# A change to a kernel

A Trainium2 kernel in raw Bass. Each change is traced through the code before it is run; then its result is given, and at the end why.

## The inputs

From the reference program:

~~~python
D_MODEL = 1024
BATCH = 1
SEQ = 256
DEPTH = 4
DEC_BATCH = 8
DEC_SEQ = 1
PAST_LEN = 256
PAGE_SIZE = 128
N_MIXERS = 3
N_RET_LAYERS = (DEPTH + 2) // 3
N_POOL_LAYERS = (DEPTH + 1) // 3
N_ATT_LAYERS = DEPTH // 3
RET_HEADS = 4
RET_DK = D_MODEL // RET_HEADS
RET_DV = 2 * D_MODEL // RET_HEADS
RET_CHUNK = 128
RET_IN = 2 * RET_HEADS * RET_DK + 2 * RET_HEADS * RET_DV
POOL_WINDOWS = (2, 4, 8, 16)
POOL_GROUPS = len(POOL_WINDOWS)
POOL_GW = D_MODEL // POOL_GROUPS
POOL_PREV = max(POOL_WINDOWS) - 1
ATT_GROUPS = ((128, 1), (512, 4), (2048, 16))
ATT_HEADS = 16
ATT_DH = D_MODEL // ATT_HEADS
ATT_IN = len(ATT_GROUPS) * 3 * ATT_HEADS * ATT_DH
FFN_HIDDEN = ((8 * D_MODEL + 3 * 256 - 1) // (3 * 256)) * 256
NORM_EPS = 1e-6
GN_EPS = 1e-5
NEG_INF = -1e30
kernel_name = 'hybrid_retention_pool_dilated_decoder_step'
_drawn_inputs = setup_inputs
def setup_inputs(seed: int = 0) -> dict:
    key = jax.random.key(seed)
    ks = jax.random.split(key, 16)
    d = D_MODEL
    def nrm(k, shape, scale=1.0):
        return jax.random.normal(k, shape, jnp.float32) * scale
    wb = [min(w, PAST_LEN) for (w, _) in ATT_GROUPS]
    return {
        'x_prompt': nrm(ks[0], (BATCH, SEQ, d)),
        'x_sample': nrm(ks[1], (DEC_BATCH, DEC_SEQ, d)),
        'state_ret': nrm(ks[2], (N_RET_LAYERS, DEC_BATCH, RET_HEADS, RET_DK, RET_DV)),
        'state_pool': nrm(ks[3], (N_POOL_LAYERS, DEC_BATCH, POOL_PREV, d)),
        'cache_kv_g0': nrm(ks[4], (N_ATT_LAYERS, DEC_BATCH, wb[0], 2, ATT_HEADS, ATT_DH)),
        'cache_kv_g1': nrm(ks[5], (N_ATT_LAYERS, DEC_BATCH, wb[1], 2, ATT_HEADS, ATT_DH)),
        'cache_kv_g2': nrm(ks[6], (N_ATT_LAYERS, DEC_BATCH, wb[2], 2, ATT_HEADS, ATT_DH)),
        'norm_gains': 1.0 + nrm(ks[7], (DEPTH, 4, d), 0.05),
        'w_in_ret': nrm(ks[8], (N_RET_LAYERS, d, RET_IN), d ** -0.5),
        'w_out_ret': nrm(ks[9], (N_RET_LAYERS, RET_HEADS * RET_DV, d), (RET_HEADS * RET_DV) ** -0.5),
        'w_grp_pool': nrm(ks[10], (N_POOL_LAYERS, POOL_GROUPS, POOL_GW, POOL_GW), POOL_GW ** -0.5),
        'scale_pool': 1.0 + nrm(ks[11], (N_POOL_LAYERS, d), 0.1),
        'w_in_attn': nrm(ks[12], (N_ATT_LAYERS, d, ATT_IN), d ** -0.5),
        'w_out_attn': nrm(ks[13], (N_ATT_LAYERS, d, d), d ** -0.5),
        'w_ffn_in': nrm(ks[14], (DEPTH, d, 2 * FFN_HIDDEN), d ** -0.5),
        'w_ffn_out': nrm(ks[15], (DEPTH, FFN_HIDDEN, d), FFN_HIDDEN ** -0.5),
    }
def setup_inputs(seed=0):
    import zlib
    import numpy as np
    out = dict(_drawn_inputs(seed))
    spreads = {}
    factors = {}
    for name, (base, spread) in spreads.items():
        noise = np.random.default_rng([zlib.crc32(name.encode()), seed]).standard_normal(out[name].shape)
        drawn = base * np.exp(spread * noise) if base else spread * noise
        out[name] = __import__('jax').numpy.asarray(drawn.astype(out[name].dtype))
    for name, factor in factors.items():
        out[name] = (out[name] * factor).astype(out[name].dtype)
    return out
~~~

## The kernel

This version passes the check below. Parts that the changes do not touch are left out, as marked.

~~~python
from contextlib import ExitStack
import numpy as np
import concourse.bass as bass
from concourse import mybir
F32 = mybir.dt.float32
F32R = mybir.dt.float32r
ALU = mybir.AluOpType
ACT = mybir.ActivationFunctionType
AX = mybir.AxisListType
P = 128
D = 1024
SEQ = 256
DECB = 8
T = SEQ + DECB
KD = D // P
DEPTH = 4
FFN = 2816
KF = FFN // P
# ... lines 19 to 25 left out
UC = 256
UMAX = 8 * UC
RAW = 3
SPL = 3
FO_K = ((0, 6), (6, 11), (11, 17), (17, 22))
N_SUB = 2 * DEPTH
# ... lines 32 to 82 left out
def trunk(nc, io):
    (x_prompt, x_sample, state_ret, state_pool, cache0, cache1, cache2, gains_d, w_in_ret, w_out_ret,
     w_grp, scale_pool, w_in_attn, w_out_attn, w_ffn_in, w_ffn_out, t_base, t_ret, t_pool, t_att,
     y_prompt, y_sample, ret_p, ret_s, pool_p, pool_s, kv0_p, kv0_s, kv1_p, kv1_s, kv2_p, kv2_s) = io
# ... lines 87 to 90 left out
    where = {}
    for sub in range(N_SUB):
# ... lines 93 to 126 left out
    NU = len(units)
    size = [int(np.prod(u.shape[1:])) for u in units]
    on_pool = []
    for sub in range(N_SUB):
        end = where[sub + 1, "in"] if sub + 1 < N_SUB else NU
        whole = sub % 2 == 0 and sub // 2 % 3 == 0
        after = sub % 2 == 1 and sub // 2 % 3 == 0
        on_pool += [u % 2 == 1 or (whole and n >= 2) or (after and n < 2)
                    for n, u in enumerate(range(where[sub, "in"], end))]
    lo_count = [sum(on_pool[v] == on_pool[u] for v in range(u + 1)) for u in range(NU)]
    pair_at = {}
    npair = 0
    for sub in range(N_SUB):
# ... lines 140 to 142 left out
        elif sub // 2 % 3 == 0:
            npair += 24
        elif sub // 2 % 3 == 2:
            npair += 36
        pair_at[sub, "out"] = npair
# ... lines 148 to 153 stand in the diff
    with ctx:
        def sb(name, shape, dt=F32, stack=ctx):
            return stack.enter_context(nc.sbuf_tensor(name, shape, dt))
        def sem(name):
            return ctx.enter_context(nc.semaphore(name))
        acc = ctx.enter_context(nc.psum_tensor("acc", [P, 4, 512], F32))
        mix = ctx.enter_context(nc.psum_tensor("mix", [P, 4, 512], F32))
        raw = sb("raw", [P, RAW, UMAX])
        w_hi = sb("w_hi", [P, SPL, UMAX], F32R)
        w_lo = sb("w_lo", [P, SPL, UMAX], F32R)
        xT = sb("xT", [P, KD, T])
        y = sb("y", [P, KD, T])
        sq = sb("sq", [P, KD, T])
        g_hi = sb("g_hi", [P, KD, T], F32R)
        g_lo = sb("g_lo", [P, KD, T], F32R)
        tbase = sb("tbase", [P, 2 * P + 2])
        gains = sb("gains", [P, KD, 17])
# ... lines 171 to 176 stand in the diff
            h_hi = sb("h_hi", [P, KF, T], F32R, s)
            h_lo = sb("h_lo", [P, KF, T], F32R, s)
# ... lines 179 to 182 left out
        with ExitStack() as s:
            ro_hi = sb("ro_hi", [P, 16, T], F32R, s)
            ro_lo = sb("ro_lo", [P, 16, T], F32R, s)
# ... lines 186 to 224 left out
            rows_out = sb("rows_out", [P, 2, D], F32, s)
            srows_out = sb("srows_out", [DECB, D], F32, s)
# ... lines 227 to 236 left out
        dP, dst = sq[0:32, 6, 0:UC], sq[0:32, 7, 2 * P:2 * P + 4]
# ... lines 238 to 246 left out
        def scores_in(i):
            wide_bank = mix[:, 2:4, :] if i <= 24 else acc[:, 2 * (i % 2):2 * (i % 2) + 2, :]
            return wide_bank.rearrange("p b n -> p (b n)")
        dbias = tatt[:, 9 * P:9 * P + 2 * AH].rearrange("p (x h) -> p x h", x=2)
# ... lines 251 to 257 stand in the diff
        ao_hi_ready, ao_lo_ready = sem("ao_hi_ready"), sem("ao_lo_ready")
        stat, std_ready, rstd_ready = sem("stat"), sem("std_ready"), sem("rstd_ready")
        x_new, g_hi_ready, g_lo_ready = sem("x_new"), sem("g_hi_ready"), sem("g_lo_ready")
        x_squared, pre_summed = sem("x_squared"), sem("pre_summed")
# ... lines 262 to 296 left out
        q_staged = sem("q_staged")
        qb_done, qb_read, ds_ready, ds_turned, dmax_ready, dp_exp, dp_ready, dpt_done, dpt_ready, dpv_done, \
# ... lines 299 to 305 stand in the diff
            def cache_part(quad, kv):
                buf, landed = ((kc, kc_in), (vc, vc_in))[kv]
                cols = slice(quad * UC, (quad + 1) * UC)
                v0 = cache0[0].rearrange("b w t h e -> w b t (h e)")[:, :, kv, cols]
                sp.dma_start(buf[:, :, 0, :], v0).then_inc(landed, 16)
                v1 = cache1[0].rearrange("b (w s) t h e -> w b s t (h e)", s=4)[:, :, 0, kv, cols]
                sp.dma_start(buf[0:64, :, 1, :], v1).then_inc(landed, 16)
                v2 = cache2[0].rearrange("b (w s) t h e -> w b s t (h e)", s=16)[:, :, 0, kv, cols]
                sp.dma_start(buf[64:80, :, 1, :], v2).then_inc(landed, 16)
            for u in range(NU):
                n = u - where[ATT_SUB, "in"]
                if n in (18, 27, 36):
                    sp.wait_ge(qb_read, 8 * (n // 9 - 1))
                    cache_part(n // 9 - 1, 0)
                if n in (22, 31, 40):
                    sp.wait_ge(dpv_read, 2 * ((n - 4) // 9 - 1))
                    cache_part((n - 4) // 9 - 1, 1)
                if u >= RAW:
                    v = u - RAW
                    sp.wait_ge(lo_by_pool if on_pool[v] else lo_by_dve, lo_count[v])
# ... lines 326 to 331 stand in the diff
            def hi(u):
                if u >= NU:
                    return
                act.wait_ge(raw_landed[u % RAW], 16 * (u // RAW + 1))
                if u >= SPL:
                    act.wait_ge(unit_done, u - SPL + 1)
# ... lines 338 to 365 stand in the diff
            sqf = sq[:, :, :].rearrange("p k t -> p (k t)")
            act.dma_start(sqf[0:DECB, 0:D], x_sample.rearrange("b s d -> (b s) d")).then_inc(in_x, 16)
            act.dma_start(sqf[0:16, D:2 * D], gains_d.rearrange("l g d -> (l g) d")).then_inc(in_x, 16)
            act.dma_start(sqf[16:17, D:2 * D], scale_pool).then_inc(in_x, 16)
            hi(0)
            hi(1)
            def ret_mixer(sub):
                r = ret_subs.index(sub)
                u0 = where[sub, "in"]
                if r:
                    act.wait_ge(unit_done, u0)
# ... lines 377 to 390 left out
                def sample_out(gh, par):
                    act.wait_ge(qs_done, 8 * (gh + 1))
                    A(oT[:, par, :, SEQ:T], mix[:, 0, 0:32].rearrange("p (v b) -> p v b", v=4), ACT.Copy,
                      scale=1.0 / 16).then_inc(os_ready, 1)
                def gn_square(gh):
                    act.wait_ge(gn_cent, gh + 1)
                    A(gsq[:], oT[:, gh % 2], ACT.Square).then_inc(gn_sq, 1)
                def gn_sqrt(gh):
                    act.wait_ge(gn_var, gh + 1)
                    A(gstd[:], mix[:, 0, 0:T], ACT.Sqrt, bias=eps_gn, scale=1.0 / RDV).then_inc(gn_std, 1)
                def ro_split(gh):
                    act.wait_ge(gn_out, gh + 1)
                    h = gh % RH
                    A(ro_hi[:, 4 * h:4 * h + 4, :], oT[:, gh % 2], ACT.Copy).then_inc(ro_hi_ready, 1)
                for h in range(RH):
                    gh, par = RH * r + h, h % 2
                    ub = u0 + 6 * h
                    pb = pair_at[sub, "in"] + 6 * h
                    for s in range(6):
                        if s >= 4:
                            act.wait_ge(acc_read, pb + s + 1)
                            g2 = gT[:, par, 2 * (s - 4):2 * (s - 4) + 2, :]
# ... lines 413 to 419 stand in the diff
                            act.wait_ge(tk_done, gh + 1)
                            A(k_row, mix[0:DECB, 2, 0:RDK], ACT.Copy).then_inc(krow_ready, 1)
                            if h == 0:
                                act.wait_ge(tab_ret, 16 * (r + 1))
                            A(kz[:], mix[:, 1, :].rearrange("p (c k) -> p c k", c=2), ACT.Copy,
                              scale=zeta[:, h:h + 1]).then_inc(kz_ready, 1)
                        if h and s == 3:
                            sample_out(gh - 1, 1 - par)
                        if s == 4:
# ... lines 429 to 436 left out
                            A(k_stack[32:40, :], k_row, ACT.Copy).then_inc(k_stack_hi, 1)
# ... lines 438 to 460 left out
                uo = where[sub, "out"]
# ... lines 462 to 477 left out
            def ffn(sub):
                lay = sub // 2
                u0, uo = where[sub, "in"], where[sub, "out"]
# ... lines 481 to 487 stand in the diff
                    act.wait_ge(hid_ready, n + 1)
                    A(h_hi[:, 2 * j:2 * j + 2, :], hid[:, j % 2], ACT.Copy).then_inc(h_hi_ready, 1)
                for p in range(4):
                    for j in range(4):
                        hi(uo + 4 * p + j + 2)
                    post_square(sub, p)
                post_std(sub)
            def pool_mixer(sub):
                u0 = where[sub, "out"]
# ... lines 497 to 516 left out
            def att_mixer(sub):
# ... lines 518 to 564 left out
                def scaled(i):
                    n = 3 * P * (i % 2 + 1)
                    act.wait_ge(rl_ready, i + 1)
                    A(sc[i % 2][:, 0:n], sc[i % 2][:, 0:n], ACT.Copy, scale=rl[:, i % 2:i % 2 + 1])\
                        .then_inc(p_ready, 1)
# ... lines 570 to 574 left out
                def decode(quad, s):
# ... lines 576 to 578 left out
                    if s <= 3:
# ... lines 580 to 583 left out
                        A(qsel[:].rearrange("p b (j r) -> p (b j) r", j=8),
                          tatt[:, at:at + 16].unsqueeze(2).broadcast_to([P, 16, 16]), ACT.Copy).then_inc(qsel_ready, 1)
# ... lines 586 to 599 left out
                def ao_hi(k):
# ... lines 601 to 607 stand in the diff
                        scaled(round_at(n - 1))
# ... lines 609 to 647 left out
            for sub in range(N_SUB):
# ... lines 649 to 651 left out
                elif sub == POOL_SUB:
                    pool_mixer(sub)
                elif sub == ATT_SUB:
# ... lines 655 to 671 stand in the diff
            steps = [0]
            def mark(ins):
                steps[0] += 1
                ins.then_inc(dve_step, 1)
                return steps[0]
            def link(ins):
                dve.wait_ge(dve_step, mark(ins))
            def wide(ap, n):
                return ap.unsqueeze(1).broadcast_to([ap.shape[0], n, ap.shape[-1]])
            def lo(u):
                if u >= NU or on_pool[u]:
                    return
                dve.wait_ge(hi_split, u + 1)
                TT(w_lo[:, u % SPL, 0:size[u]], raw[:, u % RAW, 0:size[u]],
# ... lines 686 to 741 stand in the diff
                def one_key(n):
# ... lines 743 to 827 left out
                uo = where[sub, "out"]
                for p in range(4):
                    post_evac(sub, p, uo + (2, 3, 5, 7)[p])
            def ffn(sub):
                lay = sub // 2
# ... lines 833 to 839 stand in the diff
                    dve.wait_ge(unit_done, u0 + 2 * j + 2)
                    if n:
                        dve.wait_ge(hid_ready, n)
                    TT(up[:], pair_bank(p0 + 2 * j + 1), wide(rstd_pre[:], 2), ALU.mult).then_inc(acc_read, 1)
                    dve.wait_ge(acc_read, p0 + 2 * j + 2)
# ... lines 845 to 847 left out
                    TT(hid[:, j % 2], up[:], silu_gate[:, j % 2], ALU.mult).then_inc(hid_ready, 1)
# ... lines 849 to 852 left out
            def pool_mixer(sub):
                u0 = where[sub, "out"]
# ... lines 855 to 883 left out
            def att_mixer(sub):
# ... lines 885 to 936 left out
                def decode_end(q, s):
                    if s == 5:
                        dve.wait_ge(dp_exp, q + 1)
                        link(nc.vector.reciprocal(dst[:, 2:3], dst[:, 1:2]))
                        TS(dP, dP, dst[:, 2:3], None, ALU.mult).then_inc(dp_ready, 1)
                    if s >= 7:
                        t = s - 7
                        dve.wait_ge(dpv_done, 2 * q + t + 1)
                        for half in range(2):
                            a = 64 * half
                            src = mix[a:a + 64, 3, 320 + 32 * t:352 + 32 * t].rearrange("p (b h) -> p b h", h=4)
                            ins = nc.vector.tensor_copy(y[a:a + 64, 2 * q + t, SEQ:T], src[:, :, 2 * t + half])
                        ins.then_inc(dpv_read, 1)
                def ao_lo(k):
                    dve.wait_ge(ao_hi_ready, k + 1)
                    TT(g_lo[:, k, :], y[:, k, :], g_hi[:, k, :].bitcast(F32), ALU.subtract).then_inc(ao_lo_ready, 1)
                for n in range(36):
                    quad, s = n // 9, n % 9
                    if quad:
# ... lines 956 to 962 stand in the diff
                    dve.wait_ge(unit_done, u0 + n + 1)
                    if kind == 0:
                        STT(aq[:, par, g], pair_bank(p0 + n), ADH ** -0.5, wide(rstd_pre[:], 2),
                            ALU.mult, ALU.mult).then_inc(acc_read, 1)
                    else:
                        TT(ak[:, par, g] if kind == 1 else av, pair_bank(p0 + n),
                           wide(rstd_pre[:], 2), ALU.mult).then_inc(acc_read, 1)
                    if s == 7:
                        dve.wait_ge(acc_read, p0 + n)
                        if quad:
                            dve.wait_ge(qr_turned, quad)
                        nc.vector.tensor_copy(qstage.rearrange("p t (g b) -> p g t b", g=3),
                                              aq[:, par, :, :, SEQ:T]).then_inc(q_staged, 1)
# ... lines 976 to 995 left out
                for p in range(4):
# ... lines 997 to 1003 stand in the diff
                    pool_mixer(sub)
                elif sub == ATT_SUB:
                    att_mixer(sub)
# ... lines 1007 to 1012 stand in the diff
            def lo(u):
                if u >= NU or not on_pool[u]:
                    return
                pool.wait_ge(hi_split, u + 1)
                TT(w_lo[:, u % SPL, 0:size[u]], raw[:, u % RAW, 0:size[u]],
                   w_hi[:, u % SPL, 0:size[u]].bitcast(F32), ALU.subtract).then_inc(lo_by_pool, 1)
            def ret_mixer(sub):
                r = ret_subs.index(sub)
                u0 = where[sub, "in"]
                if r:
                    pool.wait_ge(unit_done, u0)
# ... lines 1024 to 1078 left out
        def _(pe):
            MM, TR = nc.tensor.matmul, nc.tensor.transpose
            def proj(u, pair, x_hi, x_lo, ks, first=True, last=True, ready=None, at=0,
                     done=True, between=()):
                between = dict(enumerate(between))
                def part_over(j, k):
                    if k == len(ks) - 1 and ready is None and between.get(j):
                        between[j]()
                pe.wait_ge(hi_split, u + 1)
                if first and pair >= 2:
                    pe.wait_ge(acc_read, pair - 1)
                order = [(t, k) for t in range(2) for k in range(len(ks))]
                if ready is not None:
                    order = [(t, k) for k in range(len(ks)) for t in range(2)]
                for t, k in order:
                    if ready is not None and t == 0:
                        ready(ks[k])
                    o = (at + k) * UC + t * P
                    out, wh = acc[:, 2 * (pair % 2) + t, 0:T], w_hi[:, u % SPL, o:o + P]
                    MM(out, wh, x_hi[:, ks[k], :], start=first and k == 0, stop=False)
                    MM(out, wh, x_lo[:, ks[k], :], start=False, stop=False)
                    part_over(t, k)
                pe.wait_ge(lo_by_pool if on_pool[u] else lo_by_dve, lo_count[u])
                for t, k in order:
                    o = (at + k) * UC + t * P
                    ins = MM(acc[:, 2 * (pair % 2) + t, 0:T], w_lo[:, u % SPL, o:o + P], x_hi[:, ks[k], :],
                             start=False, stop=last and k == len(ks) - 1)
                    if t == 0:
# ... lines 1107 to 1116 stand in the diff
                        pe.wait_ge(*wait)
# ... lines 1118 to 1127 stand in the diff
            pe.wait_ge(in_tab, 16)
            pe.wait_ge(in_x, 64)
            for k in range(KD):
# ... lines 1131 to 1137 left out
            def ret_mixer(sub):
                r = ret_subs.index(sub)
                u0 = where[sub, "in"]
# ... lines 1141 to 1169 left out
                def gn_variance(gh):
                    pe.wait_ge(gn_cent, gh + 1)
                    column_sums([(gsq[:, 0, :], (gn_sum2, gh + 1)), (gsq[:, 1, :], None)], gn_var)
                for h in range(RH):
                    gh, par = RH * r + h, h % 2
                    ub, pb = u0 + 6 * h, pair_at[sub, "in"] + 6 * h
# ... lines 1176 to 1185 stand in the diff
                                pe.wait_ge(o_ready, 2 * gh)
                            for c in range(2):
                                for kt in range(2):
                                    ins = MM(mix[:, 1, c * P:(c + 1) * P], rk[:, kt, c * P:(c + 1) * P],
# ... lines 1190 to 1217 left out
                        if s == 5:
# ... lines 1219 to 1244 left out
                            pe.sem_inc(s1_done, 1)
                uo, po = where[sub, "out"], pair_at[sub, "out"]
                first_half, pieces = list(range(8)), (list(range(8, 12)), list(range(12, 16)))
                pe.wait_ge(ro_lo_ready, RH * r + 2)
                for p in range(2):
                    n = 24 + 4 * p
                    proj(uo + p, po + p, ro_hi, ro_lo, first_half, last=False,
                         between=(lambda: sample(n), lambda: sample(n + 1), lambda: sample(n + 2)))
# ... lines 1253 to 1257 left out
                proj(uo + 3, po + 1, ro_hi, ro_lo, pieces[0], first=False, last=False, done=False)
                gn_variance(RH * r + 3)
                pe.wait_ge(ro_lo_ready, RH * r + 4)
                for p in range(2):
# ... lines 1262 to 1282 stand in the diff
                n = DECB * PREV
                for k in range(KD):
                    ins = TR(mix[:, 1 + k // 4, (k % 4) * n:(k % 4 + 1) * n], prev[:, k * P:(k + 1) * P],
                             ident[0:n, 0:n])
# ... lines 1287 to 1289 left out
                for bank in range(4):
                    for k in range(4):
                        a, b = (SEQ - PREV, SEQ) if bank < 2 else (SEQ, T)
                        ins = TR(mix[0:b - a, bank, k * P:(k + 1) * P], xn[:, 4 * (bank % 2) + k, a:b], ident)
# ... lines 1294 to 1300 stand in the diff
                turned, scored = [0], [0]
                def banks_free():
# ... lines 1303 to 1317 left out
                def turn_rows(m):
                    quad, g, kind = m // 9, m % 9 // 3, m % 3
                    src = ak[:, quad % 2, g] if kind == 1 else av
# ... lines 1321 to 1405 left out
                    pe.wait_ge(ao_lo_ready, k + 1)
# ... lines 1407 to 1415 stand in the diff
                        decode_read(quad - 1, s)
# ... lines 1417 to 1435 left out
                proj(uo, po, g_hi, g_lo, [0, 1, 2, 3], last=False, ready=ao_wait, done=False)
# ... lines 1437 to 1444 stand in the diff
                elif sub == POOL_SUB:
                    pool_mixer(sub)
                elif sub == ATT_SUB:
                    att_mixer(sub)
# ... lines 1449 to 1463 stand in the diff
_OUTS = [(1, SEQ, D), (DECB, 1, D), (2, 1, RH, RDK, RDV), (2, DECB, RH, RDK, RDV), (1, 1, PREV, D),
# ... lines 1465 to 1481 left out
~~~

## The check

Each version is built for the chip and then run in the instruction-level simulator with its race detector on. The run must end, and the outputs must be finite and agree with the reference within bounds. A version can fail by a data race, a semaphore race, a deadlock, NaN or inf, wrong values, a read of memory that it has not written, or a refusal by the build. The simulator fills memory that was never written with NaN and refuses most reads of bytes that still belong to an earlier tile. The race detector takes semaphore waits and drains, with what follows from them, as order. Queue order serves between TensorE's matmuls and transposes, except in the row-tile case below; on another engine it does not order a compute instruction's write after an earlier compute instruction's read, whatever the distance. It also counts as data races, when nothing orders them, two engines on one PSUM bank and 32-partition quadrant, reads included; two matmuls from different row tiles of one tiling mode into one bank and quadrant; and two Pool instructions in which different Q7 cores both read or both write the same 16 partitions, the cores being counted from each operand's start partition. A wait on an engine's compute instruction covers its earlier compute instructions. Most reads of SBUF or PSUM bytes last written under another tensor's name are refused, padding included.

## Change 1, to the kernel above

~~~diff
--- before.py
+++ after.py
@@ -148,6 +148,10 @@
         npair += 4
     ret_subs = [s for s in range(0, N_SUB, 2) if s // 2 % 3 == 0]
     POOL_SUB, ATT_SUB = 2, 4
+    def out_end(sub):
+        return where[sub + 1, "in"] if sub + 1 < N_SUB else NU
+    def x_at(sub, k):
+        return 5 * sub + (1, 2, 3, 3, 4, 4, 5, 5)[k]
     def gbase(sub):
         return KD * (sub - (1 if sub > POOL_SUB else 0))
     ctx = ExitStack()
@@ -171,6 +175,7 @@
         std = sb("std", [P, T])
         rstd_post = sb("rstd_post", [P, T])
         rstd_pre = sb("rstd_pre", [P, T])
+        warm = sb("warm", [P, 1])
         ident, ones = tbase[:, 0:P], tbase[:, P:2 * P]
         eps_rms, eps_gn = tbase[:, 2 * P:2 * P + 1], tbase[:, 2 * P + 1:2 * P + 2]
         with ExitStack() as s:
@@ -251,7 +256,7 @@
         in_x, in_tab = sem("in_x"), sem("in_tab")
         raw_landed = [sem(f"raw_landed{i}") for i in range(RAW)]
         hi_split, lo_by_dve, lo_by_pool = sem("hi_split"), sem("lo_by_dve"), sem("lo_by_pool")
-        unit_done, acc_read = sem("unit_done"), sem("acc_read")
+        unit_done, half_done, acc_read = sem("unit_done"), sem("half_done"), sem("acc_read")
         init_turned, init_read = sem("init_turned"), sem("init_read")
         dve_step = sem("dve_step")
         y_squared, y_gained, post_summed = sem("y_squared"), sem("y_gained"), sem("post_summed")
@@ -299,7 +304,8 @@
             dpv_read = (sem("qb_done"), sem("qb_read"), sem("ds_ready"), sem("ds_turned"), sem("dmax_ready"),
                         sem("dp_exp"), sem("dp_ready"), sem("dpt_done"), sem("dpt_ready"), sem("dpv_done"),
                         sem("dpv_read"))
-        fin_turned, fin_ready, stored = sem("fin_turned"), sem("fin_ready"), sem("stored")
+        fin_turned, fin_by_act, fin_by_dve, stored = (
+            sem("fin_turned"), sem("fin_by_act"), sem("fin_by_dve"), sem("stored"))
         block = ctx.enter_context(nc.Block())
         @block.sync
         def _(sp):
@@ -326,6 +332,14 @@
                 k = units[u].shape[1]
                 sp.dma_start(raw[:, u % RAW, 0:k * UC].rearrange("p (k n) -> p k n", k=k), units[u])\
                     .then_inc(raw_landed[u % RAW], 16)
+            for half in range(2):
+                cols = slice(512 * half, 512 * half + 512)
+                sp.wait_ge(fin_by_act, 2 * half + 2)
+                sp.dma_start(y_sample.rearrange("b s d -> (b s) d")[:, cols], srows_out[:, cols]).then_inc(stored, 16)
+                sp.wait_ge(fin_by_dve, half + 1)
+                sp.dma_start(y_prompt[0].rearrange("(c p) d -> p c d", p=P)[:, :, cols], rows_out[:, :, cols])\
+                    .then_inc(stored, 16)
+            sp.wait_ge(stored, 64)
         @block.scalar
         def _(act):
             A = nc.scalar.activation
@@ -338,28 +352,46 @@
                 A(w_hi[:, u % SPL, 0:size[u]], raw[:, u % RAW, 0:size[u]], ACT.Copy).then_inc(hi_split, 1)
             def pre_norm(sub):
                 kind = 0 if sub % 2 == 0 else 2
+                for j in range(4):
+                    if sub != POOL_SUB:
+                        for k in (2 * j, 2 * j + 1):
+                            act.wait_ge(x_new, x_at(sub, k))
+                            A(g_hi[:, k, :], xT[:, k, :], ACT.Copy,
+                              scale=gains[:, k, 4 * (sub // 2) + kind:4 * (sub // 2) + kind + 1])\
+                                .then_inc(g_hi_ready, 1)
+                    act.wait_ge(x_new, x_at(sub, 2 * j + 1))
+                    A(sq[:, 2 * j:2 * j + 2, :], xT[:, 2 * j:2 * j + 2, :], ACT.Square).then_inc(x_squared, 1)
                 if sub != POOL_SUB:
-                    for k in range(KD):
-                        act.wait_ge(x_new, 4 * sub + k // 2 + 1)
-                        A(g_hi[:, k, :], xT[:, k, :], ACT.Copy,
-                          scale=gains[:, k, 4 * (sub // 2) + kind:4 * (sub // 2) + kind + 1])\
-                            .then_inc(g_hi_ready, 1)
-                act.wait_ge(x_new, 4 * sub + 4)
-                A(sq[:], xT[:], ACT.Square).then_inc(x_squared, 1)
+                    hi(where[sub, "in"] + 2)
                 act.wait_ge(stat, 2 * sub + 1)
                 A(std[:], mix[:, 0, 0:T], ACT.Sqrt, bias=eps_rms, scale=1.0 / D).then_inc(std_ready, 1)
-            def post_square(sub, p):
-                act.wait_ge(acc_read, pair_at[sub, "out"] + p + 1)
-                A(sq[:, 2 * p:2 * p + 2, :], y[:, 2 * p:2 * p + 2, :], ACT.Square).then_inc(y_squared, 1)
-                act.wait_ge(y_squared, 4 * sub + p + 1)
+            def post_gain(sub, p):
+                kind = 1 if sub % 2 == 0 else 3
                 for k in (2 * p, 2 * p + 1):
-                    kind = 1 if sub % 2 == 0 else 3
                     ins = A(y[:, k, :], y[:, k, :], ACT.Copy,
                             scale=gains[:, k, 4 * (sub // 2) + kind:4 * (sub // 2) + kind + 1])
                 ins.then_inc(y_gained, 1)
+            def post_square(sub, p):
+                pair = pair_at[sub, "out"] + p
+                if p < 3:
+                    act.wait_ge(acc_read, pair + 1)
+                    A(sq[:, 2 * p:2 * p + 2, :], y[:, 2 * p:2 * p + 2, :], ACT.Square).then_inc(y_squared, 1)
+                    act.wait_ge(y_squared, 5 * sub + p + 1)
+                    post_gain(sub, p)
+                else:
+                    A(warm[:], eps_rms, ACT.Sqrt)
+                    for t in range(2):
+                        if t == 0:
+                            act.wait_ge(half_done, sub + 1)
+                        else:
+                            act.wait_ge(unit_done, out_end(sub))
+                        A(sq[:, 6 + t, :], acc[:, 2 * (pair % 2) + t, 0:T], ACT.Square,
+                          scale=gains[:, 6 + t, 16:17] if sub == POOL_SUB else 1.0).then_inc(y_squared, 1)
             def post_std(sub):
                 act.wait_ge(stat, 2 * sub + 2)
                 A(std[:], mix[:, 0, 0:T], ACT.Sqrt, bias=eps_rms, scale=1.0 / D).then_inc(std_ready, 1)
+                act.wait_ge(acc_read, pair_at[sub, "out"] + 4)
+                post_gain(sub, 3)
             act.dma_start(tbase[:], t_base).then_inc(in_tab, 16)
             act.dma_start(y[:, :, :].rearrange("p k t -> p (k t)")[:, 0:2 * D].rearrange("p (c d) -> p c d", c=2),
                           x_prompt[0].rearrange("(c p) d -> p c d", p=P)).then_inc(in_x, 16)
@@ -413,7 +445,8 @@
                             A(g2, g2, ACT.Silu).then_inc(g_silu, 1)
                         if h and s < 4:
                             st_move(8 * (h - 1) + 2 * s)
-                        hi(ub + s + 2)
+                        if h or s:
+                            hi(ub + s + 2)
                         if h and s < 4:
                             st_move(8 * (h - 1) + 2 * s + 1)
                         if s == 3:
@@ -481,7 +514,8 @@
                 p0 = pair_at[sub, "in"]
                 for j in range(KF // 2):
                     n = (KF // 2) * lay + j
-                    hi(u0 + 2 * j + 2)
+                    if j:
+                        hi(u0 + 2 * j + 2)
                     act.wait_ge(acc_read, p0 + 2 * j + 1)
                     A(silu_gate[:, j % 2], gate[:, j % 2], ACT.Silu).then_inc(silu_done, 1)
                     hi(u0 + 2 * j + 3)
@@ -601,7 +635,8 @@
                     A(g_hi[:, k, :], y[:, k, :], ACT.Copy).then_inc(ao_hi_ready, 1)
                 for n in range(36):
                     quad, s = n // 9, n % 9
-                    hi(u0 + n + 2)
+                    if n:
+                        hi(u0 + n + 2)
                     if quad:
                         decode(quad - 1, s)
                     if round_at(n - 1) is not None:
@@ -655,17 +690,12 @@
                     att_mixer(sub)
                 else:
                     ret_mixer(sub)
-            for j in range(6):
-                act.wait_ge(fin_turned, j + 1)
-                half = slice((j % 2) * 512, (j % 2) * 512 + 512)
-                if j < 4:
-                    A(rows_out[:, j // 2, half], mix[:, j, :], ACT.Copy).then_inc(fin_ready, 1)
-                else:
-                    A(srows_out[:, half], acc[0:DECB, j - 4, :], ACT.Copy).then_inc(fin_ready, 1)
-            act.wait_ge(fin_ready, 6)
-            act.dma_start(y_prompt[0].rearrange("(c p) d -> p c d", p=P), rows_out[:]).then_inc(stored, 16)
-            act.dma_start(y_sample.rearrange("b s d -> (b s) d"), srows_out[:]).then_inc(stored, 16)
-            act.wait_ge(stored, 32)
+            for half in range(2):
+                cols = slice(512 * half, 512 * half + 512)
+                act.wait_ge(fin_turned, 3 * half + 1)
+                A(rows_out[:, 0, cols], mix[:, half, :], ACT.Copy).then_inc(fin_by_act, 1)
+                act.wait_ge(fin_turned, 3 * half + 3)
+                A(srows_out[:, cols], acc[0:DECB, half, :], ACT.Copy).then_inc(fin_by_act, 1)
         @block.vector
         def _(dve):
             TT, TS, STT = nc.vector.tensor_tensor, nc.vector.tensor_scalar, nc.vector.scalar_tensor_tensor
@@ -686,56 +716,89 @@
                    w_hi[:, u % SPL, 0:size[u]].bitcast(F32), ALU.subtract).then_inc(lo_by_dve, 1)
             def pair_bank(pair):
                 return acc[:, 2 * (pair % 2):2 * (pair % 2) + 2, 0:T]
-            def rest(sub):
+            def g_rest(sub, k):
+                if sub == N_SUB or sub == POOL_SUB:
+                    return
                 kind = 0 if sub % 2 == 0 else 2
+                dve.wait_ge(g_hi_ready, gbase(sub) + k + 1)
+                STT(g_lo[:, k, :], xT[:, k, :],
+                    gains[:, k, 4 * (sub // 2) + kind:4 * (sub // 2) + kind + 1],
+                    g_hi[:, k, :].bitcast(F32), ALU.mult, ALU.subtract).then_inc(g_lo_ready, 1)
+            def pre_sum(sub):
+                dve.wait_ge(x_squared, 4 * sub + 2)
+                link(TT(sq[:, 0:2, :], sq[:, 0:2, :], sq[:, 2:4, :], ALU.add))
+            def pre_rest(sub):
+                dve.wait_ge(x_squared, 4 * sub + 3)
+                TT(sq[:, 0:2, :], sq[:, 0:2, :], sq[:, 4:6, :], ALU.add).then_inc(pre_summed, 1)
                 if sub != POOL_SUB:
-                    for k in range(KD):
-                        dve.wait_ge(g_hi_ready, gbase(sub) + k + 1)
-                        STT(g_lo[:, k, :], xT[:, k, :],
-                            gains[:, k, 4 * (sub // 2) + kind:4 * (sub // 2) + kind + 1],
-                            g_hi[:, k, :].bitcast(F32), ALU.mult, ALU.subtract).then_inc(g_lo_ready, 1)
-                dve.wait_ge(x_squared, sub + 1)
-                link(TT(sq[:, 0:4, :], sq[:, 0:4, :], sq[:, 4:8, :], ALU.add))
-                TT(sq[:, 0:2, :], sq[:, 0:2, :], sq[:, 2:4, :], ALU.add).then_inc(pre_summed, 1)
+                    lo(where[sub, "in"] + 2)
                 dve.wait_ge(std_ready, 2 * sub + 1)
                 link(nc.vector.reciprocal(rstd_pre[:], std[:]))
             def post_evac(sub, p, u):
                 if p == 3:
-                    dve.wait_ge(y_squared, 4 * sub + 3)
+                    dve.wait_ge(y_squared, 5 * sub + 3)
                     TT(sq[:, 0:2, :], sq[:, 0:2, :], sq[:, 4:6, :], ALU.add).then_inc(post_summed, 1)
                 pair = pair_at[sub, "out"] + p
-                dve.wait_ge(unit_done, u + 1)
-                if sub == POOL_SUB:
-                    TS(y[:, 2 * p, :], acc[:, 2 * (pair % 2), 0:T], gains[:, 2 * p, 16:17], None, ALU.mult)
-                    TS(y[:, 2 * p + 1, :], acc[:, 2 * (pair % 2) + 1, 0:T], gains[:, 2 * p + 1, 16:17], None,
-                       ALU.mult).then_inc(acc_read, 1)
+                if p < 3:
+                    dve.wait_ge(unit_done, u + 1)
+                if p == 3 or sub == POOL_SUB:
+                    for t in range(2):
+                        if p == 3:
+                            dve.wait_ge(y_squared, 5 * sub + 4 + t)
+                        dst, src = y[:, 2 * p + t, :], acc[:, 2 * (pair % 2) + t, 0:T]
+                        if sub == POOL_SUB:
+                            ins = TS(dst, src, gains[:, 2 * p + t, 16:17], None, ALU.mult)
+                        else:
+                            ins = nc.vector.tensor_copy(dst, src)
+                    ins.then_inc(acc_read, 1)
                 else:
                     nc.vector.tensor_copy(y[:, 2 * p:2 * p + 2, :], pair_bank(pair)).then_inc(acc_read, 1)
-                if p == 1 or p == 2:
-                    dve.wait_ge(y_squared, 4 * sub + 2)
                 if p == 2:
+                    dve.wait_ge(y_squared, 5 * sub + 2)
                     link(TT(sq[:, 0:2, :], sq[:, 0:2, :], sq[:, 2:4, :], ALU.add))
             def post_update(sub):
                 dve.wait_ge(std_ready, 2 * sub + 2)
                 link(nc.vector.reciprocal(rstd_post[:], std[:]))
-                scaled = {}
-                for p in range(5):
-                    if p < 4:
-                        yp = y[:, 2 * p:2 * p + 2, :]
-                        dve.wait_ge(y_gained, 4 * sub + p + 1)
-                        scaled[p] = mark(TT(yp, yp, wide(rstd_post[:], 2), ALU.mult))
-                    if p:
-                        q = slice(2 * p - 2, 2 * p)
-                        dve.wait_ge(dve_step, scaled[p - 1])
-                        TT(xT[:, q, :], xT[:, q, :], y[:, q, :], ALU.add).then_inc(x_new, 1)
-                dve.wait_ge(x_new, 4 * (sub + 2))
+                nxt = sub + 1
+                done = {}
+                def scaled(a, b):
+                    dve.wait_ge(y_gained, 4 * sub + a // 2 + 1)
+                    done[a] = mark(TT(y[:, a:b, :], y[:, a:b, :], wide(rstd_post[:], b - a), ALU.mult))
+                def added(a, b):
+                    dve.wait_ge(dve_step, done[a])
+                    TT(xT[:, a:b, :], xT[:, a:b, :], y[:, a:b, :], ALU.add).then_inc(x_new, 1)
+                scaled(0, 1)
+                added(0, 1)
+                scaled(1, 2)
+                g_rest(nxt, 0)
+                added(1, 2)
+                scaled(2, 4)
+                g_rest(nxt, 1)
+                added(2, 4)
+                scaled(4, 6)
+                g_rest(nxt, 2)
+                g_rest(nxt, 3)
+                added(4, 6)
+                scaled(6, 8)
+                g_rest(nxt, 4)
+                g_rest(nxt, 5)
+                added(6, 8)
+                if nxt < N_SUB:
+                    pre_sum(nxt)
+                    g_rest(nxt, 6)
+                    g_rest(nxt, 7)
+                    pre_rest(nxt)
             for k in range(KD):
                 dve.wait_ge(init_turned, k + 1)
                 nc.vector.tensor_copy(gains[:, k, :], mix[:, k % 4, T:T + 17])
                 nc.vector.tensor_copy(xT[:, k, :], mix[:, k % 4, 0:T]).then_inc(init_read, 1)
             dve.wait_ge(init_read, KD)
-            dve.sem_inc(x_new, 4)
+            dve.sem_inc(x_new, 5)
             lo(0)
+            for k in range(KD):
+                g_rest(0, k)
+            pre_sum(0)
+            pre_rest(0)
             def ret_mixer(sub):
                 r = ret_subs.index(sub)
                 u0 = where[sub, "in"]
@@ -833,7 +896,8 @@
                 u0, uo, p0 = where[sub, "in"], where[sub, "out"], pair_at[sub, "in"]
                 for j in range(KF // 2):
                     n = (KF // 2) * lay + j
-                    lo(u0 + 2 * j + 2)
+                    if j:
+                        lo(u0 + 2 * j + 2)
                     dve.wait_ge(unit_done, u0 + 2 * j + 1)
                     TT(gate[:, j % 2], pair_bank(p0 + 2 * j), wide(rstd_pre[:], 2), ALU.mult).then_inc(acc_read, 1)
                     lo(u0 + 2 * j + 3)
@@ -956,7 +1020,8 @@
                         decode(quad - 1, s)
                     if round_at(n - 1) is not None:
                         inverse(round_at(n - 1))
-                    lo(u0 + n + 2)
+                    if n:
+                        lo(u0 + n + 2)
                     if quad:
                         decode_end(quad - 1, s)
                     par, g, kind = quad % 2, s // 3, s % 3
@@ -997,7 +1062,6 @@
                     lo(uo + p + 2)
                     post_evac(sub, p, uo + p)
             for sub in range(N_SUB):
-                rest(sub)
                 if sub % 2:
                     ffn(sub)
                 elif sub == POOL_SUB:
@@ -1007,6 +1071,10 @@
                 else:
                     ret_mixer(sub)
                 post_update(sub)
+            for half in range(2):
+                dve.wait_ge(fin_turned, 3 * half + 2)
+                nc.vector.tensor_copy(rows_out[:, 1, 512 * half:512 * half + 512], mix[:, 2 + half, :])\
+                    .then_inc(fin_by_dve, 1)
         @block.gpsimd
         def _(pool):
             TT = nc.gpsimd.tensor_tensor
@@ -1107,10 +1175,45 @@
                         part_over(2, k)
                 if done:
                     ins.then_inc(unit_done, 1)
-            def g_ready(sub):
-                def wait(k):
+            def proj_two(sub):
+                u, pair = where[sub, "in"], pair_at[sub, "in"]
+                pe.wait_ge(hi_split, u + 2)
+                if pair:
+                    pe.wait_ge(acc_read, pair)
+                for k in range(KD):
+                    if k == 6:
+                        pre_stat(sub)
                     pe.wait_ge(g_lo_ready, gbase(sub) + k + 1)
-                return wait
+                    for i in range(2):
+                        for t in range(2):
+                            out, wh = acc[:, 2 * ((pair + i) % 2) + t, 0:T], w_hi[:, (u + i) % SPL, k * UC + t * P:
+                                                                                  k * UC + t * P + P]
+                            MM(out, wh, g_hi[:, k, :], start=(k == 0), stop=False)
+                            MM(out, wh, g_lo[:, k, :], start=False, stop=False)
+                    for i in range(2):
+                        if k == 0:
+                            pe.wait_ge(lo_by_pool if on_pool[u + i] else lo_by_dve, lo_count[u + i])
+                        for t in range(2):
+                            ins = MM(acc[:, 2 * ((pair + i) % 2) + t, 0:T],
+                                     w_lo[:, (u + i) % SPL, k * UC + t * P:k * UC + t * P + P], g_hi[:, k, :],
+                                     start=False, stop=(k == KD - 1))
+                        if k == KD - 1:
+                            ins.then_inc(unit_done, 1)
+            def proj_last(u, pair, x_hi, x_lo, ks, first):
+                pe.wait_ge(hi_split, u + 1)
+                pe.wait_ge(lo_by_pool if on_pool[u] else lo_by_dve, lo_count[u])
+                if first:
+                    pe.wait_ge(acc_read, pair - 1)
+                for t in range(2):
+                    out = acc[:, 2 * (pair % 2) + t, 0:T]
+                    for k in range(len(ks)):
+                        wh = w_hi[:, u % SPL, k * UC + t * P:k * UC + t * P + P]
+                        MM(out, wh, x_hi[:, ks[k], :], start=first and k == 0, stop=False)
+                        MM(out, wh, x_lo[:, ks[k], :], start=False, stop=False)
+                    for k in range(len(ks)):
+                        ins = MM(out, w_lo[:, u % SPL, k * UC + t * P:k * UC + t * P + P], x_hi[:, ks[k], :],
+                                 start=False, stop=(k == len(ks) - 1))
+                    ins.then_inc(unit_done if t else half_done, 1)
             def column_sums(parts, signal):
                 for j, (src, wait) in enumerate(parts):
                     if wait:
@@ -1118,10 +1221,11 @@
                     ins = MM(mix[:, 0, 0:T], ones, src, start=(j == 0), stop=(j == len(parts) - 1))
                 ins.then_inc(signal, 1)
             def pre_stat(sub):
-                column_sums([(sq[:, 0, :], (pre_summed, sub + 1)), (sq[:, 1, :], None)], stat)
+                column_sums([(sq[:, 0, :], (pre_summed, sub + 1)), (sq[:, 1, :], None),
+                             (sq[:, 6, :], (x_squared, 4 * sub + 4)), (sq[:, 7, :], None)], stat)
             def post_stat(sub):
                 column_sums([(sq[:, 0, :], (post_summed, sub + 1)), (sq[:, 1, :], None),
-                             (sq[:, 6, :], (y_squared, 4 * sub + 4)), (sq[:, 7, :], None)], stat)
+                             (sq[:, 6, :], (y_squared, 5 * sub + 4)), (sq[:, 7, :], (y_squared, 5 * sub + 5))], stat)
             KK = list(range(KD))
             yf = y[:, :, :].rearrange("p k t -> p (k t)")
             sqf = sq[:, :, :].rearrange("p k t -> p (k t)")
@@ -1176,10 +1280,10 @@
                     for s in range(6):
                         n = 8 * (h - 1) + 2 * s
                         samples = (lambda: sample(n), None, lambda: sample(n + 1)) if h and s < 4 else ()
-                        proj(ub + s, pb + s, g_hi, g_lo, KK,
-                             ready=g_ready(sub) if h == 0 and s == 0 else None, between=samples)
                         if h == 0 and s == 0:
-                            pre_stat(sub)
+                            proj_two(sub)
+                        elif h or s > 1:
+                            proj(ub + s, pb + s, g_hi, g_lo, KK, between=samples)
                         if s == 2:
                             pe.wait_ge(acc_read, pb + 2)
                             if gh:
@@ -1262,21 +1366,25 @@
                     proj(uo + 2 + p, po + p, ro_hi, ro_lo, pieces[1], first=False, at=4)
                 for p in (2, 3):
                     for j in range(2):
-                        proj(uo + 2 * p + j, po + p, ro_hi, ro_lo, list(range(8 * j, 8 * j + 8)),
-                             first=(j == 0), last=(j == 1))
+                        if (p, j) == (3, 1):
+                            proj_last(uo + 7, po + 3, ro_hi, ro_lo, list(range(8, 16)), first=False)
+                        else:
+                            proj(uo + 2 * p + j, po + p, ro_hi, ro_lo, list(range(8 * j, 8 * j + 8)),
+                                 first=(j == 0), last=(j == 1))
             def ffn(sub):
                 lay = sub // 2
                 u0, uo = where[sub, "in"], where[sub, "out"]
                 p0, po = pair_at[sub, "in"], pair_at[sub, "out"]
-                proj(u0, p0, g_hi, g_lo, KK, ready=g_ready(sub))
-                pre_stat(sub)
-                proj(u0 + 1, p0 + 1, g_hi, g_lo, KK)
+                proj_two(sub)
                 for j in range(2, KF):
                     proj(u0 + j, p0 + j, g_hi, g_lo, KK)
                 for p in range(4):
                     for j, (a, b) in enumerate(FO_K):
                         pe.wait_ge(h_lo_ready, (KF // 2) * lay + (b + 1) // 2)
-                        proj(uo + 4 * p + j, po + p, h_hi, h_lo, list(range(a, b)), first=(j == 0), last=(j == 3))
+                        if (p, j) == (3, 3):
+                            proj_last(uo + 15, po + 3, h_hi, h_lo, list(range(a, b)), first=False)
+                        else:
+                            proj(uo + 4 * p + j, po + p, h_hi, h_lo, list(range(a, b)), first=(j == 0), last=(j == 3))
             def pool_mixer(sub):
                 pre_stat(sub)
                 pe.wait_ge(prev_in, 16)
@@ -1294,7 +1402,10 @@
                     ins.then_inc(xn_turned, 1)
                 for g in range(4):
                     pe.wait_ge(z_lo_ready, g + 1)
-                    proj(where[sub, "out"] + g, pair_at[sub, "out"] + g, g_hi, g_lo, [2 * g, 2 * g + 1])
+                    if g < 3:
+                        proj(where[sub, "out"] + g, pair_at[sub, "out"] + g, g_hi, g_lo, [2 * g, 2 * g + 1])
+                    else:
+                        proj_last(where[sub, "out"] + g, pair_at[sub, "out"] + g, g_hi, g_lo, [6, 7], first=True)
             def att_mixer(sub):
                 u0, p0 = where[sub, "in"], pair_at[sub, "in"]
                 uo, po = where[sub, "out"], pair_at[sub, "out"]
@@ -1407,9 +1518,8 @@
                 for n in range(36):
                     quad, s = n // 9, n % 9
                     if n == 0:
-                        proj(u0, p0, g_hi, g_lo, KK, ready=g_ready(sub))
-                        pre_stat(sub)
-                    else:
+                        proj_two(sub)
+                    elif n > 1:
                         proj(u0 + n, p0 + n, g_hi, g_lo, KK,
                              between=(lambda: decode(quad - 1, s),) if quad else ())
                     if quad:
@@ -1437,8 +1547,9 @@
                 values(31)
                 proj(uo, po, g_hi, g_lo, [4, 5], first=False, last=False, ready=ao_wait, at=4, done=False)
                 proj(uo, po, g_hi, g_lo, [6, 7], first=False, ready=ao_wait, at=6)
-                for p in range(1, 4):
+                for p in (1, 2):
                     proj(uo + p, po + p, g_hi, g_lo, KK)
+                proj_last(uo + 3, po + 3, g_hi, g_lo, KK, first=True)
             for sub in range(N_SUB):
                 if sub % 2:
                     ffn(sub)
@@ -1449,15 +1560,16 @@
                 else:
                     ret_mixer(sub)
                 post_stat(sub)
-            pe.wait_ge(x_new, 4 * (N_SUB + 1))
-            for j in range(6):
-                for k in range(4):
-                    kk = 4 * (j % 2) + k
-                    if j < 4:
-                        ins = TR(mix[:, j, k * P:(k + 1) * P], xT[:, kk, (j // 2) * P:(j // 2 + 1) * P], ident)
-                    else:
-                        ins = TR(acc[0:DECB, j - 4, k * P:(k + 1) * P], xT[:, kk, SEQ:T], ident)
-                ins.then_inc(fin_turned, 1)
+            for half in range(2):
+                pe.wait_ge(x_new, x_at(N_SUB, 4 * half + 3))
+                for c in range(3):
+                    for k in range(4):
+                        kk = 4 * half + k
+                        if c < 2:
+                            ins = TR(mix[:, 2 * c + half, k * P:(k + 1) * P], xT[:, kk, c * P:(c + 1) * P], ident)
+                        else:
+                            ins = TR(acc[0:DECB, half, k * P:(k + 1) * P], xT[:, kk, SEQ:T], ident)
+                    ins.then_inc(fin_turned, 1)
 _INS = ["x_prompt", "x_sample", "state_ret", "state_pool", "cache_kv_g0", "cache_kv_g1", "cache_kv_g2",
         "norm_gains", "w_in_ret", "w_out_ret", "w_grp_pool", "scale_pool", "w_in_attn", "w_out_attn",
         "w_ffn_in", "w_ffn_out"]
~~~

### Trace

1. Hunks in order.
 - `out_end` and `x_at` helpers; `warm` [P,1]; semaphores `half_done`, `fin_by_act`, `fin_by_dve`.
 - SP takes over the four final stores.
 - ACT: `pre_norm` squares in four pieces and issues `hi(in+2)`; `post_square` p=3 reads `acc` directly; `post_std` gains y[6:8] afterwards; the first in-loop `hi` is skipped; final copies are split with DVE.
 - DVE: `rest` becomes `g_rest`, `pre_sum`, `pre_rest`, interleaved in `post_update`; `post_evac` and the first `lo` change.
 - PE: `proj_two`, `proj_last`, four-part `pre_stat`, final turns by half.

2. Do the `x_new` counts agree? `post_update` increments at `added(0,1)`, `(1,2)`, `(2,4)`, `(4,6)`, `(6,8)`: five. The start gives `dve.sem_inc(x_new, 5)`. For sub 0, `x_at(0,7)` = 5. For sub 4, k=3 needs 23, reached at the third add after 20. At the end `x_at(8,3)` = 43 and `x_at(8,7)` = 45 = 5+40. They agree.

3. The removed `dve.wait_ge(x_new, 4*(sub+2))` ordered DVE's own xT writes before later reads. `g_rest(nxt,k)` waits `g_hi_ready` at gbase+k+1, which ACT raises after `x_at(sub,k)`, so the add of column k has completed. For the pool mixer, `pre_rest` waits `std_ready`, behind `stat`, behind `x_squared` 4s+4, behind `x_at(s,7)`. The order survives.

4. Can DVE and ACT wait on each other in the interleaving? `g_rest(nxt,0)` needs g_hi 0, which needs 5n+1 (already added). `g_rest` 1 follows the second add, 2 and 3 the third, 4 and 5 the fourth, 6 and 7 the fifth. ACT's square j=0 needs only count 2, j=1 count 3. `pre_sum` waits `x_squared` 4n+2 and `pre_rest` 4n+3, both raised without anything later from DVE. Neither stalls.

5. Square sums: sq[0:2] += sq[2:4] is linked by `dve_step`, then += sq[4:6] raises `pre_summed`. PE adds sq 6 and 7 after `x_squared` 4s+4. All eight columns are counted once. ACT rewrites sq only after `x_new` for this sub, which follows `std_ready` and hence PE's `post_stat` reads.

6. `proj_two`, first trip u=0, pair=0: waits `hi_split` 2; both are issued by `hi(0)`, `hi(1)`. Unit 0 lo is by DVE, unit 1 (`u % 2 == 1`) by Pool, waited at k=0 through `lo_count`. Four acc banks are opened with `start=(k == 0)` and closed at k=7; `unit_done` rises twice. For pair>0, `acc_read >= pair` frees both bank pairs. `pre_stat` at k=6 needs DVE to pass g_lo 6 and 7, whose g_hi do not depend on PE's progress. No cycle in the printed lines. Pool's body order is left out; its printed `lo` waits only `hi_split`.

7. Does the earlier `hi(u0+2)` overwrite a live slot? It waits `unit_done >= u0`, so unit u0-1, the former user of slot (u0+2)%3, is finished. SP's raw load waits for the lo of u0-1. PE already waited for that lo. DVE's `lo(u0+2)` waits `hi_split` u0+3, which ACT issues before it waits `stat`. The loops skip exactly that unit: `if h or s`, `if j`, `if n`. In retention sub 0 unit 2 is Pool's (`whole and n >= 2`), so DVE's call returns. No duplicate increment arises. The next in-loop call, `hi(u0+3)`, needs `unit_done` u0+1, which `proj_two` gives.

8. `y_squared` is 5 per sub: three whole pieces, two halves. p<3 waits 5s+p+1; DVE waits 5s+2 at p=2, 5s+3 at p=3, then 5s+4+t per half; PE waits 5s+4 and 5s+5. `y_gained` stays 4: `scaled(0,1)` and `scaled(1,2)` wait 4s+1, then +2, +3, +4.

9. PSUM conflict in the last pair? `proj_last` finishes t=0 in bank 2*(pair%2), raises `half_done`, then writes the next bank. ACT reads t=0 while PE writes t=1: different banks. DVE copies t=0 only after ACT's square of it, while ACT may read t=1: different banks. DVE t=1 waits 5s+5. The pool case squares with `scale=gains[:, 6+t, 16:17]`, equal to the square of DVE's scaled y. `out_end(sub)` for the ffn is uo+16, for retention uo+8, for pool and attention uo+4, matching the old `u + 1`.

10. y[6:8] gain: ACT waits `acc_read` po+4, so DVE's copies are complete; the squares no longer read y there, so no self hazard. The removed DVE wait at p=1 guarded no printed access: the first sum stands at p=2 behind 5s+2.

11. `proj_last` values: the retention tail uses ks 8..15 with first=False over the bank opened by uo+6; the ffn tail uses 17..21; the pool tail [6,7] with first=True waits `acc_read` pair-1. Offsets are `k * UC + t * P`, as in `proj` with at=0. Each adds hi·hi, hi·lo, lo·hi.

12. g_hi and g_lo are overwritten for the next sub. In attention and pool the out projection reads them until the t=1 matmuls; ACT passed `unit_done >= out_end` before `pre_norm`, and DVE passed `y_squared` 5s+5. Both writes are ordered.

13. `warm` is written by ACT before each last pair. Between two such writes ACT passes `stat` and `x_new` waits that follow later ACT instructions, so the writes are ordered. eps_rms landed with `in_tab`, which PE awaited before the first stat. Growth is one small tensor.

14. Final: half h turns into mix h, mix 2+h and acc h, counts 3h+1, 3h+2, 3h+3. ACT reads mix h and acc h; DVE reads mix 2+h. While half 0 is read, PE writes banks 1, 3 and acc 1. `x_new` 43 implies the last `stat` read and acc evacuation are over. SP waits `fin_by_act` 2h+2 and `fin_by_dve` h+1, covering both c rows of rows_out and srows_out under those names. Four stores give 64.

15. Hidden lines could use `x_new`, `x_squared` or `y_squared` with old counts; nothing printed shows one. The riskiest new access is ACT and DVE reading the last pair's banks while PE still fills the second; `half_done` and the per-half `y_squared` waits close it. A pass is expected.

Verdict before the run: it passes the check (chance of passing: 83 in 100).

### Result

The version passed the check. It also gave the right result on a Trainium2 chip.

## Why change 1 passed

A near version failed with a data race:

~~~text
PsumBankConflict: PSUM bank conflict (core 0): Activation READ(acc) and the earlier DVE READ(acc) both use PSUM bank 2, partitions 0-31, and nothing orders them: the earlier instruction is DVE instruction #174 and engine Activation is only synchronized with DVE instructions through #171.
Prior Instruction I-3342 : DVE TensorCopy wait:S[half_done]>=1 out=[dt.float32@y_set+1584:[[2112, 128], [1, 264]]] in=[dt.float32@acc_set+1024:[[2048, 128], [1, 264]]] 
Current Instruction I-979 : ACT Activation wait:S[half_done]>=1 out=[dt.float32@sq_set+1584:[[2112, 128], [1, 264]]] in=[dt.float32@acc_set+1024:[[2048, 128], [1, 264]], 0, 1, 0] func=ActivationFunctionType.Square  update:S[y_squared]++1
~~~

From that version to this one:

~~~diff
--- before.py
+++ after.py
@@ -740,12 +740,10 @@
                     TT(sq[:, 0:2, :], sq[:, 0:2, :], sq[:, 4:6, :], ALU.add).then_inc(post_summed, 1)
                 pair = pair_at[sub, "out"] + p
-                if p == 3:
-                    dve.wait_ge(half_done, sub + 1)
-                else:
+                if p < 3:
                     dve.wait_ge(unit_done, u + 1)
                 if p == 3 or sub == POOL_SUB:
                     for t in range(2):
-                        if p == 3 and t == 1:
-                            dve.wait_ge(unit_done, u + 1)
+                        if p == 3:
+                            dve.wait_ge(y_squared, 5 * sub + 4 + t)
                         dst, src = y[:, 2 * p + t, :], acc[:, 2 * (pair % 2) + t, 0:T]
                         if sub == POOL_SUB:
~~~

The last pair is where it could most easily break. ACT squares each bank straight from `acc`, and DVE must copy the same bank to `y`. `proj_last` fills the first bank, raises `half_done`, then fills the second while the first is read.

`dve.wait_ge(y_squared, 5 * sub + 4 + t)` keeps this right. ACT raises 5s+4 after squaring the first bank and 5s+5 after the second, so DVE reads each bank only after ACT has finished with it. The increment also implies that PE has finished that bank.

The near version had DVE wait for `half_done` and then `unit_done`, the same events that release ACT. Its message names the pair: the `TensorCopy` and the `Square`, both waiting `half_done>=1`, both reading `acc_set+1024`, PSUM bank 2. The t=1 pair was likely exposed in the same way through `unit_done`; the message does not name it.

The deciding rule is that two engines may not touch one PSUM bank and 32-partition quadrant unordered, even when both only read. It comes from the message and the stated check, and the Trainium skill's PSUM page reports the same for the chip.

The trace in hindsight. Step 9 decided it: "DVE copies t=0 only after ACT's square of it" is the order that the near version lacks. Step 8 supports it with recounted values: five `y_squared` increments per sub, with DVE waiting 5s+4 and 5s+5. Step 6 rested partly on Pool's unprinted body order, and step 15 left open hidden lines with old counts. The passing result settles both doubts for the checker, and the chip run gave the right result.

To carry over. When a change lets a second engine read a PSUM bank that another engine evacuates, check that something orders one reader after the other, such as a wait for the other reader's own increment. A shared wait on the matmul orders both after the write but leaves the two reads unordered.
